# A change to a kernel

A Trainium2 kernel in Tile. Each change is traced through the code before it is run; then its result is given, and at the end why.

## The inputs

From the reference program:

~~~python
D_MODEL = 1024
BATCH = 1
SEQ = 1024
DEPTH = 2
N_A = DEPTH // 2
N_B = DEPTH - N_A
CHUNK = 64
LEFT_CHUNKS = 8
BAND = (LEFT_CHUNKS + 1) * CHUNK
PAD = LEFT_CHUNKS * CHUNK
D_RNN = D_MODEL
LRU_BLOCKS = 8
LRU_BW = D_RNN // LRU_BLOCKS
CONV_W = 4
LRU_C = 8.0
N_HEADS = 16
HEAD_DIM = D_MODEL // N_HEADS
MAX_REL = 2 * CHUNK
MIN_REL = -(CHUNK - 1)
NREL = MAX_REL - MIN_REL + 1
D_FF = 4 * D_MODEL
EPS = 1e-6
kernel_name = 'yoco_rglru_chunk_relbias_hybrid'
_drawn_inputs = setup_inputs
def setup_inputs(seed: int = 0) -> dict:
    key = jax.random.key(seed)
    ks = jax.random.split(key, 24)
    f32 = jnp.float32
    def nrm(k, shape, fan_in):
        return jax.random.normal(k, shape, f32) * (fan_in ** -0.5)
    def gain(k, shape):
        return 1.0 + 0.05 * jax.random.normal(k, shape, f32)
    x = jax.random.normal(ks[0], (BATCH, SEQ, D_MODEL), f32)
    a_norm = gain(ks[1], (N_A, D_MODEL))
    a_w_in = nrm(ks[2], (N_A, D_MODEL, 2 * D_RNN), D_MODEL)
    a_conv_w = nrm(ks[3], (N_A, CONV_W, D_RNN), CONV_W)
    a_conv_b = 0.01 * jax.random.normal(ks[4], (N_A, D_RNN), f32)
    a_w_gate = nrm(ks[5], (N_A, LRU_BLOCKS, LRU_BW, 2 * LRU_BW), LRU_BW)
    a_b_gate = 0.01 * jax.random.normal(ks[6], (N_A, LRU_BLOCKS, 2 * LRU_BW), f32)
    u = jax.random.uniform(ks[7], (N_A, D_RNN), f32, 0.9, 0.999)
    base = u ** (1.0 / LRU_C)
    a_lambda = jnp.log(base) - jnp.log1p(-base)
    a_w_out = nrm(ks[8], (N_A, D_RNN, D_MODEL), D_RNN)
    kv_norm = gain(ks[9], (D_MODEL,))
    w_kv = nrm(ks[10], (D_MODEL, 2 * N_HEADS * HEAD_DIM), D_MODEL)
    k_norm = gain(ks[11], (HEAD_DIM,))
    b_norm = gain(ks[12], (N_B, D_MODEL))
    b_w_q = nrm(ks[13], (N_B, D_MODEL, N_HEADS * HEAD_DIM), D_MODEL)
    b_q_norm = gain(ks[14], (N_B, HEAD_DIM))
    b_rel_bias = 0.1 * jax.random.normal(ks[15], (N_B, N_HEADS, NREL), f32)
    b_w_o = nrm(ks[16], (N_B, N_HEADS * HEAD_DIM, D_MODEL), N_HEADS * HEAD_DIM)
    mlp_norm = gain(ks[17], (DEPTH, D_MODEL))
    w_up = nrm(ks[18], (DEPTH, D_MODEL, D_FF), D_MODEL)
    w_down = nrm(ks[19], (DEPTH, D_FF, D_MODEL), D_FF)
    return {'x': x, 'a_norm': a_norm, 'a_w_in': a_w_in, 'a_conv_w': a_conv_w,
            'a_conv_b': a_conv_b, 'a_w_gate': a_w_gate, 'a_b_gate': a_b_gate,
            'a_lambda': a_lambda, 'a_w_out': a_w_out, 'kv_norm': kv_norm, 'w_kv': w_kv,
            'k_norm': k_norm, 'b_norm': b_norm, 'b_w_q': b_w_q, 'b_q_norm': b_q_norm,
            'b_rel_bias': b_rel_bias, 'b_w_o': b_w_o, 'mlp_norm': mlp_norm,
            'w_up': w_up, 'w_down': w_down}
def setup_inputs(seed=0):
    import zlib
    import numpy as np
    out = dict(_drawn_inputs(seed))
    spreads = {}
    factors = {'a_b_gate': 8.0,
     'kv_norm': 5.237,
     'k_norm': 8.0,
     'b_norm': 8.0,
     'b_q_norm': 8.0,
     'b_rel_bias': 8.0}
    for name, (base, spread) in spreads.items():
        noise = np.random.default_rng([zlib.crc32(name.encode()), seed]).standard_normal(out[name].shape)
        drawn = base * np.exp(spread * noise) if base else spread * noise
        out[name] = __import__('jax').numpy.asarray(drawn.astype(out[name].dtype))
    for name, factor in factors.items():
        out[name] = (out[name] * factor).astype(out[name].dtype)
    return out
~~~

## The kernel

This version passes the check below. Parts that the changes do not touch are left out, as marked.

~~~python
# ... lines 1 to 3 stand in the diff
from concourse import mybir
from concourse._compat import with_exitstack
from concourse.masks import make_identity
F32 = mybir.dt.float32
F32R = mybir.dt.float32r
AF = mybir.ActivationFunctionType
ALU = mybir.AluOpType
P = 128
T = 1024
D = 1024
NF = 8
H2 = 512
# ... lines 16 to 33 stand in the diff
    tc: tile.TileContext,
    xT: bass.AP,
    w_in: bass.AP,
    w_gate: bass.AP,
    w_out: bass.AP,
    w_kv: bass.AP,
    w_q: bass.AP,
    w_o: bass.AP,
    w_up: bass.AP,
    w_down: bass.AP,
    vecs: bass.AP,
    hnorm: bass.AP,
    relb: bass.AP,
    outT: bass.AP,
):
    nc = tc.nc
    act, dve, pool, pe = nc.scalar, nc.vector, nc.gpsimd, nc.tensor
    cp = ctx.enter_context(tc.tile_pool(name="cp", bufs=1))
    gp = ctx.enter_context(tc.tile_pool(name="gp", bufs=NG))
    sp = ctx.enter_context(tc.tile_pool(name="sp", bufs=NS))
    wp = ctx.enter_context(tc.tile_pool(name="wp", bufs=3))
    tp = ctx.enter_context(tc.tile_pool(name="tp", bufs=12))
    ps1 = ctx.enter_context(tc.tile_pool(name="ps1", bufs=1, space=bass.MemoryType.PSUM))
    dp = ctx.enter_context(tc.tile_pool(name="dp", bufs=1, space=bass.MemoryType.DRAM))
    cnt = [0]
    ring = [0]
    def nm(s):
        cnt[0] += 1
        return f"{s}_{cnt[0]}"
    def gf(s="g"):
        return gp.tile([P, H2], F32, tag="g", name=nm(s))
    def gr(s="r"):
        return gp.tile([P, H2], F32R, tag="g", name=nm(s))
    def sf(w=H2, s="s"):
        return sp.tile([P, w], F32, tag="s", name=nm(s))
    def tiny():
        return tp.tile([P, 1], F32, tag="t", name=nm("t"))
    def bank(tag=None):
        if tag is None:
            tag = ("pj", "tp", "sc", "pj", "tp", "sc", "po", "sc")[ring[0] % 8]
            ring[0] += 1
        return ps1.tile([P, H2], F32, tag=tag, name=nm(tag), bufs=BANKS[tag])
    def hs(h):
        return slice(h * H2, (h + 1) * H2)
    early = [PIN]
    def dma(dst, src):
        ins = nc.sync.dma_start(dst, src)
        if early[0]:
            early[0] -= 1
            tc.keep_in_program_order(ins)
    vec = cp.tile([P, NVEC, NF], F32, name="vec")
    hn = cp.tile([P, 2], F32, name="hn")
    ones = cp.tile([P, P], F32, name="ones")
    pool.memset(ones, 1.0)
    eps = cp.tile([P, 1], F32, name="eps")
    pool.memset(eps, EPS)
    bdiag = cp.tile([P, P], F32R, name="bdiag")
    pool.memset(bdiag.bitcast(F32), 0.0)
    pool.memset(bdiag.bitcast(F32)[0:64, 0:64], 1.0)
    pool.memset(bdiag.bitcast(F32)[64:128, 64:128], 1.0)
    ident = cp.tile([P, P], F32, name="ident")
    make_identity(nc, ident)
    g_kv, g_q = vec[:, V_KVN, :], vec[:, V_BN, :]
    wlist = [(w_in[NF], None, dve)]
    for n in range(1, NF):
        wlist.append((w_in[NF + n], None, dve if n < 3 else pool))
        if n >= LAG:
            wlist.append((w_in[n - LAG], None, pool))
    wlist += [(w_in[n], None, pool) for n in range(NF - LAG, NF)]
    wlist += [(w_out[j], None, dve) for j in range(NF)]
    def mlp_weights(layer):
        for c in range(NCHUNK):
            for m in range(4):
                wlist.append((w_up[layer, c * 4 + m], None, dve))
            for m in range(4):
# ... lines 109 to 128 stand in the diff
        act.activation(wh, raw, AF.Copy)
# ... lines 130 to 137 stand in the diff
        wh, wl = w
        n = len(xs)
        for k in range(n) if span is None else span:
            xh, xl = xs[k][half]
            pe.matmul(ps, lhsT=wh[:, k0 + k, :], rhs=xh, start=k == 0, stop=False)
            pe.matmul(ps, lhsT=wh[:, k0 + k, :], rhs=xl, start=False, stop=False)
            pe.matmul(ps, lhsT=wl[:, k0 + k, :], rhs=xh, start=False, stop=k == n - 1)
    def split(src, gain=None):
        h = gr("h")
        l = gr("l")
        if gain is None:
            act.activation(h, src, AF.Copy)
            dve.tensor_tensor(l, src, h.bitcast(F32), ALU.subtract)
        else:
            act.activation(h, src, AF.Copy, scale=gain)
            dve.scalar_tensor_tensor(l, src, gain, h.bitcast(F32), ALU.mult, ALU.subtract)
        return h, l
    def lnexp():
        tc.keep_in_program_order(act.preload_act_table_set("natural_log_exp_and_others"))
    def newton(r, ssum, n):
        t = sf()
        act.activation(t, r, AF.Square, scale=(0.5 / n) ** 0.5)
        dve.scalar_tensor_tensor(t, ssum, n * EPS, t, ALU.add, ALU.mult)
        dve.scalar_tensor_tensor(r, t, 1.5, r, ALU.subtract, ALU.mult)
    class Norm:
        def __init__(self):
            self.acc = [None, None]
        def add(self, half, x, eng=dve, sq=None):
            q = gf("acc") if self.acc[half] is None else sf()
            if sq is None:
                act.activation(q, x, AF.Square)
            else:
                sq.tensor_tensor(q, x, x, ALU.mult)
            if self.acc[half] is None:
                self.acc[half] = q
            else:
                eng.tensor_tensor(self.acc[half], self.acc[half], q, ALU.add)
        def rneg(self, half):
            s = bank()
            pe.matmul(s, lhsT=ones, rhs=self.acc[half], start=True, stop=True)
            r = gf("rneg")
            act.activation(r, s, AF.Ln, scale=1.0 / D, bias=eps)
            act.activation(r, r, AF.Exp, scale=-0.5)
            newton(r, s, D)
            return r
    lnexp()
    n1 = Norm()
    R = []
    X = [[None, None] for _ in range(NF)]
    xin = [[None, None] for _ in range(NF)]
    for h in range(2):
        for k in range(NF):
            xt = gf("x")
            dma(xt, xT[k, :, hs(h)])
            xin[k][h] = xt
# ... lines 193 to 203 stand in the diff
        n1.add(1, xin[k][1])
    R.append(n1.rneg(1))
    gq = cp.tile([P, 1], F32, name="gq")
    gk = cp.tile([P, 1], F32, name="gk")
    dve.tensor_scalar(gq, hn[:, 0:1], 0.125, None, ALU.mult)
    dve.tensor_scalar(gk, hn[:, 1:2], -1.0, None, ALU.mult)
    lam = vec[:, V_LAM, :]
    sps = cp.tile([P, NF], F32, name="sps")
    sp4 = cp.tile([P, NF], F32, name="sp4")
    sp8 = cp.tile([P, NF], F32, name="sp8")
    e0 = cp.tile([P, NF], F32, name="e0")
    e1 = cp.tile([P, NF], F32, name="e1")
    e2 = cp.tile([P, NF], F32, name="e2")
    dve.tensor_scalar(e0, lam, -1.0, None, ALU.mult)
    dve.tensor_tensor(e1, e0, lam, ALU.max)
    act.activation(e1, e1, AF.Exp, scale=-1.0)
    dve.tensor_scalar(e2, e1, 2.0, None, ALU.add)
    dve.reciprocal(e2, e2)
    dve.tensor_tensor(e1, e1, e2, ALU.mult)
    dve.tensor_tensor(e2, e1, e1, ALU.mult)
    dve.tensor_scalar(sps, e2, 1.0 / 19, 1.0 / 17, ALU.mult, ALU.add)
    for m in (15, 13, 11, 9, 7, 5, 3, 1):
        dve.tensor_tensor(sps, sps, e2, ALU.mult)
        dve.tensor_scalar(sps, sps, 1.0 / m, None, ALU.add)
    dve.scalar_tensor_tensor(sps, sps, 2.0, e1, ALU.mult, ALU.mult)
    dve.scalar_tensor_tensor(sps, e0, 0.0, sps, ALU.max, ALU.add)
    dve.tensor_scalar(sp4, sps, 4.0, None, ALU.mult)
    dve.tensor_scalar(sp8, sps, -8.0, None, ALU.mult)
    def rec_proj(n):
        w = next_w()
        rec = []
        for h in range(2):
            ps = bank()
            mm3(ps, w, 0, X, h)
            rt = sf(H2 + 3, "rec")
            if h == 0:
                dve.memset(rt[:, 0:3], 0.0)
            else:
                dve.tensor_copy(rt[:, 0:3], rec[0][:, H2 : H2 + 3])
            dve.scalar_tensor_tensor(rt[:, 3:], ps, -1.0, R[h], ALU.mult, ALU.mult)
            rec.append(rt)
        graw = wp.tile([P, 2, P], F32, tag="graw", name=nm("graw"), bufs=1)
        dma(graw, w_gate[:, n, :].rearrange("p (a b) -> p a b", a=2))
        gh = wp.tile([P, 2, P], F32R, tag="gh", name=nm("gh"), bufs=2)
        act.activation(gh, graw, AF.Copy)
        gl = wp.tile([P, 2, P], F32R, tag="gl", name=nm("gl"), bufs=2)
        pool.tensor_tensor(gl, graw, gh.bitcast(F32), ALU.subtract)
        return rec, (gh, gl)
    def conv(n, rec):
        c, cs = [], []
        for h in range(2):
            ct = gf("c")
            act.activation(
                ct, rec[h][:, 0:H2], AF.Identity,
                scale=vec[:, V_CW, n : n + 1], bias=vec[:, V_CB, n : n + 1],
            )
            for k in range(1, 4):
                dve.scalar_tensor_tensor(
                    ct, rec[h][:, k : k + H2], vec[:, V_CW + k, n : n + 1], ct, ALU.mult, ALU.add
                )
            c.append(ct)
            cs.append(split(ct))
        return c, cs
    def gates(n, gw, c, cs):
        r, i, t = [], [], []
        for e, dst, vb in ((0, r, V_BR), (1, i, V_BI)):
            for h in range(2):
                ps = bank()
                mm3(ps, gw, e, [cs], h)
                s = gf("sig")
                act.activation(s, ps, AF.Sigmoid, bias=vec[:, vb, n : n + 1])
                dst.append(s)
        for h in range(2):
            tt = gf("tanh")
            act.activation(tt, r[h], AF.Tanh, scale=sp4[:, n : n + 1])
            t.append(tt)
            pool.tensor_tensor(i[h], i[h], c[h], ALU.mult)
        for h in range(2):
            act.activation(r[h], r[h], AF.Exp, scale=sp8[:, n : n + 1])
        return r, i, t
    def lru(r, i, t):
        u, hh = [], []
        for h in range(2):
            q = gf("q")
            dve.tensor_scalar(r[h], r[h], 1.0, None, ALU.add)
            dve.scalar_tensor_tensor(q, t[h], 1.0, r[h], ALU.add, ALU.mult)
            dve.scalar_tensor_tensor(q, q, 4.0, r[h], ALU.subtract, ALU.mult)
            u.append(q)
        for h in range(2):
            act.activation(t[h], t[h], AF.Sqrt, scale=0.25)
        for h in range(2):
            dve.tensor_scalar(r[h], u[h], -0.5, -1.0, ALU.mult, ALU.add)
            dve.scalar_tensor_tensor(t[h], t[h], -1.0, u[h], ALU.mult, ALU.mult)
            pool.tensor_tensor(t[h], t[h], i[h], ALU.mult)
            ht = u[h]
            dve.tensor_tensor_scan(
                ht, r[h], t[h], 0.0 if h == 0 else hh[0][:, H2 - 1 : H2], ALU.mult, ALU.add
            )
            hh.append(ht)
        return hh
    def gelu_gate(n):
        w = next_w()
        for h in range(2):
            ps = bank()
            mm3(ps, w, 0, X, h)
            g = sf()
            dve.scalar_tensor_tensor(g, ps, -1.0, R[h], ALU.mult, ALU.mult)
            act.activation(g, g, AF.Gelu_apprx_tanh)
            dve.tensor_tensor(g, g, HS[n][h], ALU.mult)
            Y[n][h] = split(g)
    HS = [None] * NF
    Y = [[None, None] for _ in range(NF)]
    prev = None
    for n in range(NF + 1):
        if n < NF:
            rec, gw = rec_proj(n)
        if prev is not None:
            rit = gates(n - 1, *prev)
        if n < NF:
            prev = (gw, *conv(n, rec))
# ... lines 324 to 329 left out
    def out_order(j0):
        full = [(j, h) for j in range(j0, NF - 2) for h in range(2)]
        return full + [(j, h) for h in range(2) for j in range(NF - 2, NF)]
    class Out:
        def __init__(self, resid, mg):
            self.resid, self.mg = resid, mg
            self.norm = Norm()
            self.XR = [[None, None] for _ in range(NF)]
            self.XS = [[None, None] for _ in range(NF)]
            self.rr = [None, None]
        def first(self, ps, j, h):
            xo = sf()
            dma(xo, self.resid[j, :, hs(h)])
            xt = gf("xr")
            dve.tensor_tensor(xt, ps, xo, ALU.add)
            self.XR[j][h] = xt
        def last(self, j, h):
            xt = self.XR[j][h]
            self.norm.add(h, xt)
            g = None if self.mg is None else vec[:, V_MN + self.mg, j : j + 1]
            self.XS[j][h] = split(xt, g)
            if j == NF - 1:
                self.rr[h] = self.norm.rneg(h)
        def whole(self, Z, j0):
            ws = {}
            for j, h in out_order(j0):
                if j not in ws:
                    ws[j] = next_w()
                ps = bank()
                mm3(ps, ws[j], 0, Z, h)
                self.first(ps, j, h)
                self.last(j, h)
    def mlp(o, done):
        for c in range(NCHUNK):
            HID = [[None, None] for _ in range(4)]
            for mp in range(2):
                ws = [next_w() for m in range(2)]
                for h, m in ((0, 0), (0, 1), (1, 0), (1, 1)):
                    ps = bank()
                    mm3(ps, ws[m], 0, o.XS, h)
                    z = sf()
                    dve.scalar_tensor_tensor(z, ps, 0.0, o.rr[h], ALU.max, ALU.mult)
                    hh = gr("hid")
                    act.activation(hh, z, AF.Square)
                    pool.tensor_tensor(z, z, z, ALU.mult)
                    hl = gr("hid")
                    dve.tensor_tensor(hl, z, hh.bitcast(F32), ALU.subtract)
                    HID[2 * mp + m][h] = (hh, hl)
            last = c == NCHUNK - 1
            if last:
                order = [(j, h) for jp in range(2) for h in range(2) for j in (2 * jp, 2 * jp + 1)]
                order += [(j, h) for h in range(2) for j in range(4, 8)]
            else:
                order = [(j, h) for j in range(NF) for h in range(2)]
            ws = {}
            for j, h in order:
                if j // 2 not in ws:
                    ws[j // 2] = next_w()
                ps = bank()
                mm3(ps, ws[j // 2], (j % 2) * 4, HID, h)
                x = o.XR[j][h]
                dve.tensor_tensor(x, ps, x, ALU.add)
                if last:
                    done(j, h, x)
    lnexp()
    o1 = Out(xT, 0)
    o1.whole(Y, 0)
    x2d = dp.tile([NF, P, T], F32, name="x2d")
    od = dp.tile([NF, P, T], F32, name="od")
    o2 = Out(None, None)
    def done1(j, h, x):
        dma(x2d[j, :, hs(h)], x)
        o2.XR[j][h] = x
        o2.last(j, h)
    mlp(o1, done1)
# ... lines 405 to 410 stand in the diff
            self.Q = [[None, None], [None, None]]
# ... lines 412 to 506 stand in the diff
            sc = sf(640, "sc")
            mx = 3e38
            qc = slice((i % 4) * P, (i % 4 + 1) * P)
            for kh in range(2):
# ... lines 511 to 636 stand in the diff
            ps = bank()
            xh, xl = OS[NF - 1][h]
            pe.matmul(ps, lhsT=wl7[0][:, j, :], rhs=xh, start=True, stop=False)
            pe.matmul(ps, lhsT=wl7[0][:, j, :], rhs=xl, start=False, stop=False)
            pe.matmul(ps, lhsT=wl7[1][:, j, :], rhs=xh, start=False, stop=True)
            xt = o3.XR[j][h]
            dve.tensor_tensor(xt, ps, xt, ALU.add)
            o3.last(j, h)
    o3.whole(OS, JP)
    def done2(j, h, x):
        dma(outT[j, :, hs(h)], x)
    mlp(o3, done2)
_NAMES = [
    "xT", "w_in", "w_gate", "w_out", "w_kv", "w_q", "w_o", "w_up", "w_down", "vecs", "hnorm", "relb",
]
def _layout(inp):
    import numpy as np
    f = {k: np.asarray(v) for k, v in inp.items()}
    def blocks(w):
        nb = w.shape[1] // P
        return w.reshape(NF, P, nb, P).transpose(2, 1, 0, 3)
    a = {}
# ... lines 659 to 662 left out
    a["w_kv"] = blocks(f["w_kv"])
    a["w_q"] = blocks(f["b_w_q"][0])
# ... lines 665 to 672 left out
    rows = [f["a_norm"][0]] + [f["a_conv_w"][0][k] for k in range(4)] + [f["a_conv_b"][0]]
    rows += [f["a_b_gate"][0][:, :P].reshape(-1), f["a_b_gate"][0][:, P:].reshape(-1), f["a_lambda"][0]]
    rows += [f["kv_norm"], f["b_norm"][0], f["mlp_norm"][0], f["mlp_norm"][1]]
    a["vecs"] = np.stack([r.reshape(NF, P) for r in rows]).transpose(2, 0, 1)
# ... lines 677 to 680 left out
def kernel(**inputs):
    import numpy as np
    import concourse.bacc as bacc
    from concourse.bass_utils import run_bass_kernel_spmd
# ... lines 685 to 687 left out
    for name in _NAMES:
        a = lay[name]
        arrays[f"in_{name}"] = a
        args.append(
            nc.dram_tensor(f"in_{name}", a.shape, mybir.dt.from_np(a.dtype), kind="ExternalInput").ap()
        )
    args.append(nc.dram_tensor("out_0", (NF, P, T), F32, kind="ExternalOutput").ap())
# ... lines 695 to 699 left out
~~~

## The check

Each version is built for the chip and then run in the instruction-level simulator with its race detector on. The run must end, and the outputs must be finite and agree with the reference within bounds. A version can fail by a data race, a semaphore race, a deadlock, NaN or inf, wrong values, a read of memory that it has not written, or a refusal by the build. The simulator fills memory that was never written with NaN and refuses most reads of bytes that still belong to an earlier tile. Tile gives a tile its slot at its first write; tiles of one tag take their slots in the order in which the code first writes them, while other ready work may be reordered; a deadlock over slots is found when the kernel is built.

## Change 1, to the kernel above

~~~diff
--- before.py
+++ after.py
@@ -1,3 +1,4 @@
+import heapq
 from contextlib import ExitStack
 import concourse.bass as bass
 import concourse.tile as tile
@@ -16,18 +17,92 @@
 NH = 16
 HD = 64
 EPS = 1e-6
-NG = 70
-NS = 10
+NG = 62
+NS = 15
 BANKS = {"pj": 2, "tp": 2, "po": 1, "sc": 3}
 LAG = 3
-DEPTH = 2
 PIN = 22
-HEAD = 0
-JP = 4
+START = 38
+SLACK = 4
+ROWS = 4
+FR = 0.8
+LAT = 0.15
+C_DMA = 2.4
+JP = 2
+RAWS = 2
+AHEAD = 1
+ET = mybir.EngineType
+ENG = ()
 NCHUNK = 8
 MASK = 1e30
 V_AN, V_CW, V_CB, V_BR, V_BI, V_LAM, V_KVN, V_BN, V_MN = 0, 1, 5, 6, 7, 8, 9, 10, 11
 NVEC = 13
+def c_act(n):
+    return 0.05 + n * 0.0009
+def c_dve(n):
+    return 0.07 + n * 0.00105
+def c_pool(n):
+    return 0.02 + n * 0.0012
+class Plan:
+    def __init__(self):
+        self.now = self.t = 0.0
+        self.queue, self.count, self.busy = [], 0, {}
+    def use(self, engine, cost):
+        self.busy[engine] = max(self.busy.get(engine, 0.0), self.t) + cost
+        return self.busy[engine] + LAT
+    def pe(self, columns):
+        self.now = max(self.now, self.t) + columns / 2400
+        return self.now + LAT
+    def start(self, chain, t=None):
+        self.count += 1
+        heapq.heappush(self.queue, (max(self.t, self.now) if t is None else t, self.count, chain))
+    def flush(self):
+        while self.queue and self.queue[0][0] <= self.now:
+            self.t, _, chain = heapq.heappop(self.queue)
+            y = next(chain, None)
+            if isinstance(y, float):
+                self.start(chain, y)
+            elif y is not None:
+                y.wait(chain)
+    def idle(self):
+        if not self.queue:
+            return False
+        self.now = max(self.now, self.queue[0][0])
+        return True
+class Flag:
+    def __init__(self):
+        self.at, self.waiting = None, []
+    def is_set(self, t):
+        return self.at is not None and self.at <= t
+    def set(self, t):
+        self.at = t
+        for chain in self.waiting:
+            PLAN[0].start(chain, t)
+    def wait(self, chain):
+        if self.at is None:
+            self.waiting.append(chain)
+        else:
+            PLAN[0].start(chain, max(self.at, PLAN[0].t))
+class Sema:
+    def __init__(self, n):
+        self.times, self.waiting = [0.0] * n, []
+    def free(self, t):
+        return bool(self.times) and min(self.times) <= t
+    def take(self):
+        self.times.remove(min(self.times))
+    def release(self, t):
+        if self.waiting:
+            PLAN[0].start(self.waiting.pop(0), t)
+        else:
+            self.times.append(t)
+    def wait(self, chain):
+        if self.times:
+            t = min(self.times)
+            self.times.remove(t)
+            PLAN[0].start(chain, max(t, PLAN[0].t))
+        else:
+            self.waiting.append(chain)
+PLAN = [None]
 @with_exitstack
 def tile_yoco_rglru_chunk_attention(
     ctx: ExitStack,
@@ -109,20 +184,23 @@
                 wlist.append((w_down[layer, c * 4 + m], None, dve))
     mlp_weights(0)
     for t in range(NF):
-        wlist += [(w_q[t], g_q, pool), (w_kv[t], g_kv, pool), (w_kv[NF + t], g_kv, pool)]
+        wlist += [(w_kv[t], g_kv, pool), (w_q[t], g_q, pool), (w_kv[NF + t], g_kv, pool)]
     wlist += [(w_o[j], None, dve) for j in range(JP)]
     wlist.append((w_o[:, :, NF - 1, :].rearrange("j p m -> p j m"), None, dve))
     wlist += [(w_o[j], None, dve) for j in range(JP, NF)]
     mlp_weights(1)
-    ready = []
+    loading, ready = [], []
     fetched = [0]
     def fetch():
         if fetched[0] == len(wlist):
             return
         src, gain, eng = wlist[fetched[0]]
         fetched[0] += 1
-        raw = wp.tile([P, NF, P], F32, tag="raw", name=nm("raw"), bufs=2)
+        raw = wp.tile([P, NF, P], F32, tag="raw", name=nm("raw"), bufs=RAWS)
         dma(raw, src)
+        loading.append((raw, gain, eng))
+    def prep():
+        raw, gain, eng = loading.pop(0)
         if gain is not None:
             pool.tensor_tensor(raw, raw, gain.unsqueeze(2).broadcast_to([P, NF, P]), ALU.mult)
         wh = wp.tile([P, NF, P], F32R, tag="wh", name=nm("wh"))
@@ -130,8 +208,14 @@
         wl = wp.tile([P, NF, P], F32R, tag="wl", name=nm("wl"))
         eng.tensor_tensor(wl, raw, wh.bitcast(F32), ALU.subtract)
         ready.append((wh, wl))
-    def next_w():
-        while len(ready) < 2 and fetched[0] < len(wlist):
+    def next_w(late=False):
+        while len(ready) < (1 if late else 2) and fetched[0] + len(loading) > 0:
+            if not loading:
+                if fetched[0] == len(wlist):
+                    break
+                fetch()
+            prep()
+        while len(loading) < AHEAD and fetched[0] < len(wlist):
             fetch()
         return ready.pop(0)
     def mm3(ps, w, k0, xs, half, span=None):
@@ -193,11 +277,13 @@
             if h == 0 and k == 0:
                 dma(vec, vecs)
                 fetch()
+                prep()
             X[k][h] = split(xt, vec[:, V_AN, k : k + 1])
             if h == 0:
                 n1.add(h, xt, dve, pool)
             if h == 0 and k == NF - 1:
                 fetch()
+                prep()
                 dma(hn, hnorm)
     R.append(n1.rneg(0))
     for k in range(NF):
@@ -405,6 +491,13 @@
     X, R = o2.XS, o2.rr
     EV, OD = slice(0, 64), slice(64, 128)
     SIDES = ((EV, OD), (OD, EV))
+    SLE = pool
+    KEYS, QUERIES, VALUES = range(3)
+    plan = PLAN[0] = Plan()
+    tps = Sema(BANKS["tp"])
+    scs = Sema(BANKS["sc"])
+    pos = Sema(BANKS["po"])
+    rows = Sema(ROWS)
     class Proj:
         def __init__(self, t):
             self.t = t
@@ -412,95 +505,165 @@
             self.K = [[None, None], [None, None]]
             self.KL = [None, None]
             self.VS = [None, None]
-        def normed(self, q, sh, sl, gain):
+            self.made = {(kind, h): Flag() for kind in range(3) for h in range(2)}
+        def values(self, h, ps):
+            q = gf("q")
+            dve.scalar_tensor_tensor(q, ps, -1.0, R[h], ALU.mult, ALU.mult)
+            yield plan.use("dve", c_dve(H2))
+            yield tps
+            pt = bank("tp")
+            for b in range(4):
+                pe.transpose(pt[:, b * P : (b + 1) * P], q[:, b * P : (b + 1) * P], ident)
+            yield plan.pe(8 * P)
+            pv = pt.rearrange("p (b f) -> p b f", b=4)
+            vs = []
+            for e in range(2):
+                st = gr("vs").rearrange("p (b f) -> p b f", b=4)
+                hi, lo = st[:, :, e * 64 : e * 64 + 64], st[:, :, 64 - e * 64 : 128 - e * 64]
+                src = pv[:, :, e * 64 : e * 64 + 64]
+                act.activation(hi, src, AF.Copy)
+                yield plan.use("act", c_act(256))
+                dve.tensor_tensor(lo, src, hi.bitcast(F32), ALU.subtract)
+                last = plan.use("dve", c_dve(256))
+                vs.append(st)
+            tps.release(last)
+            self.VS[h] = vs
+            self.made[VALUES, h].set(last)
+        def normed(self, kind, h, ps):
+            keys = kind == KEYS
+            q = gf("q")
+            dve.scalar_tensor_tensor(q, ps, -1.0, R[h], ALU.mult, ALU.mult)
+            yield plan.use("dve", c_dve(H2))
+            sh = gr("sh")
+            act.activation(sh, q, AF.Square)
+            plan.use("act", c_act(H2))
+            s = sf()
+            pool.tensor_tensor(s, q, q, ALU.mult)
+            yield plan.use("pool", c_pool(2 * H2))
+            sl = gr("sl")
+            SLE.tensor_tensor(sl, s, sh.bitcast(F32), ALU.subtract)
+            yield plan.use("pool", c_pool(2 * H2)) if SLE is pool else plan.use("dve", c_dve(H2))
+            yield tps
             ss = bank("tp")
             pe.matmul(ss, lhsT=bdiag, rhs=sh, start=True, stop=False)
             pe.matmul(ss, lhsT=bdiag, rhs=sl, start=False, stop=True)
+            yield plan.pe(2 * H2)
             r = gf("hr")
             act.activation(r, ss, AF.Ln, scale=1.0 / HD, bias=eps)
+            yield plan.use("act", c_act(H2))
             act.activation(r, r, AF.Exp, scale=-0.5)
-            newton(r, ss, HD)
-            dve.scalar_tensor_tensor(q, q, gain, r, ALU.mult, ALU.mult)
-        def post(self, kind, h, q, sh, sl):
-            if kind == 2:
-                pt = bank("tp")
-                for b in range(4):
-                    pe.transpose(pt[:, b * P : (b + 1) * P], q[:, b * P : (b + 1) * P], ident)
-                pv = pt.rearrange("p (b f) -> p b f", b=4)
-                vs = []
-                for e in range(2):
-                    st = gr("vs").rearrange("p (b f) -> p b f", b=4)
-                    hi, lo = st[:, :, e * 64 : e * 64 + 64], st[:, :, 64 - e * 64 : 128 - e * 64]
-                    src = pv[:, :, e * 64 : e * 64 + 64]
-                    act.activation(hi, src, AF.Copy)
-                    dve.tensor_tensor(lo, src, hi.bitcast(F32), ALU.subtract)
-                    vs.append(st)
-                self.VS[h] = vs
-                return
-            self.normed(q, sh, sl, gk if kind else gq)
+            yield plan.use("act", c_act(H2))
+            x = sf()
+            act.activation(x, r, AF.Square, scale=(0.5 / HD) ** 0.5)
+            yield plan.use("act", c_act(H2))
+            dve.scalar_tensor_tensor(x, ss, HD * EPS, x, ALU.add, ALU.mult)
+            last = plan.use("dve", c_dve(H2))
+            tps.release(last)
+            yield last
+            dve.scalar_tensor_tensor(r, x, 1.5, r, ALU.subtract, ALU.mult)
+            yield plan.use("dve", c_dve(H2))
+            dve.scalar_tensor_tensor(q, q, gk if keys else gq, r, ALU.mult, ALU.mult)
+            yield plan.use("dve", c_dve(H2))
             even, odd, low = gr("ev"), gr("od"), gr("lo")
             act.activation(even, q, AF.Copy)
+            yield plan.use("act", c_act(H2))
             dve.tensor_tensor(low, q, even.bitcast(F32), ALU.subtract)
+            yield plan.use("dve", c_dve(H2))
             ev, od, lo = (x.bitcast(F32) for x in (even, odd, low))
             dma(od[OD], ev[OD])
-            dma(od[EV], ev[OD] if kind else lo[OD])
-            dma(ev[OD], ev[EV] if kind else lo[EV])
-            if kind:
+            dma(od[EV], ev[OD] if keys else lo[OD])
+            dma(ev[OD], ev[EV] if keys else lo[EV])
+            if keys:
                 self.KL[h] = low
             for e, st in enumerate((even, odd)):
-                (self.K if kind else self.Q)[e][h] = st
+                (self.K if keys else self.Q)[e][h] = st
+            self.made[kind, h].set(plan.t + C_DMA)
         def steps(self):
-            pending = None
-            for kind in range(3):
-                w = next_w()
+            for kind in (KEYS, QUERIES, VALUES):
+                w = yield from weight()
                 for h in range(2):
                     ps = bank("pj")
-                    for p in range(4):
-                        mm3(ps, w, 0, X, h, range(2 * p, 2 * p + 2))
-                        if p == 2 and pending is not None:
-                            self.post(*pending)
-                        if p < 3:
-                            yield
-                    q = gf("q")
-                    dve.scalar_tensor_tensor(q, ps, -1.0, R[h], ALU.mult, ALU.mult)
-                    sh = sl = None
-                    if kind < 2:
-                        sh = gr("sh")
-                        act.activation(sh, q, AF.Square)
-                        s = sf()
-                        pool.tensor_tensor(s, q, q, ALU.mult)
-                        sl = gr("sl")
-                        pool.tensor_tensor(sl, s, sh.bitcast(F32), ALU.subtract)
-                    pending = (kind, h, q, sh, sl)
-                    yield
-            self.post(*pending)
-            yield
-    def bias_tile(hd):
-        b = sf(640)
+                    for k in range(NF):
+                        mm3(ps, w, 0, X, h, (k,))
+                        plan.pe(3 * H2)
+                        if k == NF - 1:
+                            plan.start(self.values(h, ps) if kind == VALUES else self.normed(kind, h, ps))
+                        yield None
+    def prepare():
+        raw, gain, eng = loading.pop(0)
+        if gain is not None:
+            pool.tensor_tensor(raw, raw, gain.unsqueeze(2).broadcast_to([P, NF, P]), ALU.mult)
+            yield plan.use("pool", 1.9)
+        wh = wp.tile([P, NF, P], F32R, tag="wh", name=nm("wh"))
+        act.activation(wh, raw, AF.Copy)
+        yield plan.use("act", c_act(2 * H2))
+        wl = wp.tile([P, NF, P], F32R, tag="wl", name=nm("wl"))
+        eng.tensor_tensor(wl, raw, wh.bitcast(F32), ALU.subtract)
+        ready.append((wh, wl))
+        coming.pop(0).set(plan.use("pool", c_pool(4 * H2)) if eng is pool else plan.use("dve", c_dve(2 * H2)))
+        fetch()
+    coming = []
+    def weight():
+        if not ready:
+            yield coming[0]
+        w = ready.pop(0)
+        if loading:
+            coming.append(Flag())
+            plan.start(prepare())
+        return w
+    def load_bias(hd):
+        b = biases[hd] = sf(640)
         dma(b, relb[hd])
+        yield plan.t + C_DMA
         pool.tensor_scalar(b, b, -1.0, 1.0, ALU.mult, ALU.mult)
         pool.memset(b[0:64, 576:640], MASK)
         pool.memset(b[64:128, 0:64], MASK)
-        return b
-    class Fill:
-        def __init__(self, gen, total, slots):
-            self.gen, self.total, self.slots = gen, total, slots
-            self.at = self.done = 0
-        def __call__(self):
-            self.at += 1
-            want = self.total * self.at // self.slots
-            while self.done < want and next(self.gen, 0) != 0:
-                self.done += 1
-        def start(self, n):
-            while self.done < n and next(self.gen, 0) != 0:
-                self.done += 1
-        def drain(self):
-            for _ in self.gen:
-                pass
-    def scores(pr, e, h, u, bias, fill):
-        mine = SIDES[e][0]
-        probs = []
-        for i in (4 * h + 2 * u, 4 * h + 2 * u + 1):
+        biased[hd].set(plan.use("pool", 1.0))
+    class Unit:
+        def __init__(self, t, e, h, u):
+            self.t, self.e, self.h, self.u = t, e, h, u
+            self.i0 = i0 = 4 * h + 2 * u
+            full = list(range(max(0, i0 - 3), i0 + 1))
+            self.jobs = [[(kb, qi) for kb in full[g : g + 2] for qi in range(2)] for g in range(0, len(full), 2)]
+            self.jobs.append([(i0 + 1, 1)] + ([(i0 - 4, 0)] if i0 >= 4 else []))
+            self.probs = [None, None]
+            self.prev, self.weighed = None, Flag()
+            self.parts = [None] * len(self.jobs)
+            self.scored = [Flag(), Flag()]
+            self.spread = [Flag() for _ in self.jobs]
+        def run(self):
+            pr = projs[self.t]
+            yield pr.made[QUERIES, self.h]
+            yield pr.made[KEYS, self.h]
+            yield biased[2 * self.t + self.e]
+            for qi in range(2):
+                plan.start(self.score(qi))
+            yield self.scored[0]
+            yield self.scored[1]
+            for x in range(len(self.jobs)):
+                yield tps
+                plan.start(self.turned(x, self.transpose(x)))
+                yield plan.pe(2 * P * len(self.jobs[x]))
+            rows.release(plan.t)
+            if self.prev is not None:
+                yield self.prev.weighed
+            yield pr.made[VALUES, self.h]
+            if self.u == 0:
+                yield pos
+                room["po"] = bank("po")
+            po = room["po"]
+            for x in range(len(self.jobs)):
+                yield self.spread[x]
+                self.weigh(x, po)
+                yield plan.pe(4 * P * len(self.jobs[x]) // (1 if x == len(self.jobs) - 1 else 2))
+            self.weighed.set(plan.t)
+            if self.u == 1:
+                yield from self.leave(po)
+        def score(self, qi):
+            e, i = self.e, self.i0 + qi
+            pr, bias = projs[self.t], biases[2 * self.t + self.e]
+            mine = SIDES[e][0]
+            h = i // 4
             k0 = max(0, i - 4) * P
             k1 = (i + 1) * P
             wdt = k1 - k0
@@ -511,126 +674,164 @@
                 a, b = max(k0, kh * H2), min(k1, (kh + 1) * H2)
                 if a >= b:
                     continue
+                yield scs
                 ps = bank("sc")
                 kc = slice(a - kh * H2, b - kh * H2)
                 pe.matmul(ps[:, kc], lhsT=pr.Q[e][h][:, qc], rhs=pr.K[e][kh][:, kc], start=True, stop=False)
-                pe.matmul(ps[:, kc], lhsT=pr.Q[e][h][mine, qc], rhs=pr.KL[kh][mine, kc], start=False, stop=True)
+                pe.matmul(
+                    ps[:, kc], lhsT=pr.Q[e][h][mine, qc], rhs=pr.KL[kh][mine, kc], start=False, stop=True
+                )
+                yield plan.pe(2 * (b - a))
                 m = tiny()
                 dve.tensor_tensor_reduce(
                     sc[:, a - k0 : b - k0], ps[:, kc], bias[:, 640 - k1 + a : 640 - k1 + b],
                     scale=1.0, scalar=mx, op0=ALU.add, op1=ALU.min, accum_out=m,
                 )
+                last = plan.use("dve", c_dve(b - a))
+                scs.release(last)
                 mx = m
+            yield last
             sm = tiny()
             act.activation(sc[:, :wdt], sc[:, :wdt], AF.Exp, scale=-1.0, bias=mx, accum_out=sm)
+            yield plan.use("act", c_act(wdt) + 0.2)
             dve.reciprocal(sm, sm)
+            yield plan.use("dve", 0.08)
             pool.tensor_scalar(sc[:, :wdt], sc[:, :wdt], sm, 1.0, ALU.mult, ALU.mult)
-            probs.append((i, k0 // P, sc))
-            fill()
-        return probs
-    def spread(probs, u, fill):
-        i0 = probs[0][0]
-        full = list(range(max(0, i0 - 3), i0 + 1))
-        jobs = [[(kb, qi) for kb in full[g : g + 2] for qi in range(2)] for g in range(0, len(full), 2)]
-        edge = [(i0 + 1, 1)] + ([(i0 - 4, 0)] if i0 >= 4 else [])
-        jobs.append(edge)
-        parts = []
-        for job in jobs:
+            self.probs[qi] = (k0 // P, sc)
+            self.scored[qi].set(plan.use("pool", c_pool(wdt)))
+        def transpose(self, x):
             pt = bank("tp")
-            for g, (kb, qi) in enumerate(job):
-                i, kb0, sc = probs[qi]
+            for g, (kb, qi) in enumerate(self.jobs[x]):
+                kb0, sc = self.probs[qi]
                 pe.transpose(pt[:, g * P : (g + 1) * P], sc[:, (kb - kb0) * P : (kb - kb0 + 1) * P], ident)
+            return pt
+        def turned(self, x, pt):
+            job = self.jobs[x]
             n = len(job) * P
+            yield plan.t + n / 1200
             ph, pl = gr("ph"), gr("pl")
             act.activation(ph[:, :n], pt[:, :n], AF.Copy)
+            yield plan.use("act", c_act(n))
             dve.tensor_tensor(pl[:, :n], pt[:, :n], ph[:, :n].bitcast(F32), ALU.subtract)
-            if job is edge:
-                parts += [(kb, ph, pl, g * P, P, u * 256 + qi * P) for g, (kb, qi) in enumerate(job)]
+            last = plan.use("dve", c_dve(n))
+            tps.release(last)
+            c = self.u * 256
+            if x == len(self.jobs) - 1:
+                part = [(kb, ph, pl, g * P, P, c + qi * P) for g, (kb, qi) in enumerate(job)]
             else:
-                parts += [(job[g][0], ph, pl, g * P, 256, u * 256) for g in range(0, len(job), 2)]
-        fill()
-        return parts
-    def weigh(pr, e, po, parts):
-        for x, (kb, ph, pl, off, wid, col) in enumerate(parts):
-            st = pr.VS[kb // 4][e][:, kb % 4, :]
-            last = x == len(parts) - 1
-            pe.matmul(po[:, col : col + wid], lhsT=st, rhs=ph[:, off : off + wid], start=x == 0, stop=False)
-            pe.matmul(po[:, col : col + wid], lhsT=st, rhs=pl[:, off : off + wid], start=False, stop=last)
+                part = [(job[g][0], ph, pl, g * P, 256, c) for g in range(0, len(job), 2)]
+            self.parts[x] = part
+            self.spread[x].set(last)
+        def weigh(self, x, po):
+            vs = projs[self.t].VS
+            final = x == len(self.jobs) - 1
+            for y, (kb, ph, pl, off, wid, col) in enumerate(self.parts[x]):
+                st = vs[kb // 4][self.e][:, kb % 4, :]
+                out = po[:, col : col + wid]
+                pe.matmul(out, lhsT=st, rhs=ph[:, off : off + wid], start=x == 0 and y == 0, stop=False)
+                pe.matmul(out, lhsT=st, rhs=pl[:, off : off + wid], start=False, stop=final)
+        def leave(self, po):
+            t, e, h = self.t, self.e, self.h
+            mine, other = SIDES[e]
+            if e == 0:
+                room[h] = gf("o")
+            o = room[h]
+            tmp = sf()
+            act.activation(tmp[mine], po[other], AF.Copy)
+            yield plan.use("act", c_act(H2))
+            dve.tensor_tensor(o[mine], po[mine], tmp[mine], ALU.add)
+            last = plan.use("dve", c_dve(H2))
+            pos.release(last)
+            yield last
+            if e == 1:
+                if t < NF - 2:
+                    dma(od[t, :, hs(h)], o)
+                else:
+                    yield from self.halves(t, h, o)
+        def halves(self, k, h, o):
+            hi, lo = gr("h"), gr("l")
+            act.activation(hi, o, AF.Copy)
+            yield plan.use("act", c_act(H2))
+            dve.tensor_tensor(lo, o, hi.bitcast(F32), ALU.subtract)
+            OS[k][h] = (hi, lo)
+            split_o[k, h].set(plan.use("dve", c_dve(H2)))
+        def reload(self, k, h):
+            ot = sf()
+            dma(ot, od[k, :, hs(h)])
+            yield plan.t + C_DMA
+            yield from self.halves(k, h, ot)
     o3 = Out(x2d, 1)
     OS = [[None, None] for _ in range(NF)]
+    split_o = {(k, h): Flag() for k in range(NF) for h in range(2)}
+    projs = []
+    room = {}
+    biases = {}
+    biased = [Flag() for _ in range(NH)]
+    units = [Unit(t, e, h, u) for t in range(NF) for e in range(2) for h in range(2) for u in range(2)]
+    for a, b in zip(units, units[1:]):
+        b.prev = a
     def wo_steps():
-        for j in range(JP):
-            w = next_w()
-            for h in range(2):
+        ws = []
+        for _ in range(JP):
+            w = yield from weight()
+            ws.append(w)
+        for h in range(2):
+            for j, (wh, wl) in enumerate(ws):
                 ps = bank("pj")
-                for p in range(4):
-                    wh, wl = w
-                    for k in range(2 * p, min(2 * p + 2, NF - 1)):
-                        xh, xl = OS[k][h]
-                        pe.matmul(ps, lhsT=wh[:, k, :], rhs=xh, start=k == 0, stop=False)
-                        pe.matmul(ps, lhsT=wh[:, k, :], rhs=xl, start=False, stop=False)
-                        pe.matmul(ps, lhsT=wl[:, k, :], rhs=xh, start=False, stop=k == NF - 2)
-                    if p < 3:
-                        yield
-                o3.first(ps, j, h)
-                yield
-    def reload(k):
-        for h in range(2):
-            ot = sf()
-            dma(ot, od[k, :, hs(h)])
-            OS[k][h] = split(ot)
-    projs = [Proj(0)]
-    for _ in projs[0].steps():
-        pass
-    units = [(t, e, h, u) for t in range(NF) for e in range(2) for h in range(2) for u in range(2)]
-    biases = {0: bias_tile(0)}
-    def fresh(t):
-        if t < NF - 1:
-            projs.append(Proj(t + 1))
-            return Fill(projs[t + 1].steps(), 25, 22)
-        return Fill(wo_steps(), 8 * JP, 24)
-    fill = fresh(0)
-    ahead = []
-    def look(x):
-        if x >= len(units):
-            return
-        t, e, h, u = units[x]
-        if (h, u) == (0, 0) and 2 * t + e + 1 < NH:
-            biases[2 * t + e + 1] = bias_tile(2 * t + e + 1)
-        ahead.append(scores(projs[t], e, h, u, biases[2 * t + e], fill if x >= DEPTH else lambda: None))
-    fill.start(HEAD)
-    for x in range(DEPTH):
-        look(x)
-    o = po = None
-    for x, (t, e, h, u) in enumerate(units):
-        if (e, h, u) == (0, 0, 0):
-            o = [gf("o") for _ in range(2)]
-        if x + DEPTH < len(units) and x > 0:
-            if units[x + DEPTH][0] != units[x + DEPTH - 1][0]:
-                fill.drain()
-                if units[x + DEPTH][0] < NF - 1:
-                    fill = fresh(units[x + DEPTH][0])
-                else:
-                    for k in range(NF - 2):
-                        reload(k)
-        if (e, h, u) == (0, 0, 0) and t == NF - 1:
-            fill = fresh(t)
-        look(x + DEPTH)
-        parts = spread(ahead.pop(0), u, fill)
-        if u == 0:
-            po = bank("po")
-        weigh(projs[t], e, po, parts)
-        if u == 1:
-            mine, other = SIDES[e]
-            tmp = sf()
-            act.activation(tmp[mine], po[other], AF.Copy)
-            dve.tensor_tensor(o[h][mine], po[mine], tmp[mine], ALU.add)
-            if e == 1:
-                if t < NF - 2:
-                    dma(od[t, :, hs(h)], o[h])
-                else:
-                    OS[t][h] = split(o[h])
-    fill.drain()
+                for k in range(NF - 1):
+                    if (h, j) == (0, JP - 1) and k < NF - 2:
+                        plan.start(units[0].reload(k, 1))
+                    yield split_o[k, h]
+                    xh, xl = OS[k][h]
+                    pe.matmul(ps, lhsT=wh[:, k, :], rhs=xh, start=k == 0, stop=False)
+                    pe.matmul(ps, lhsT=wh[:, k, :], rhs=xl, start=False, stop=False)
+                    pe.matmul(ps, lhsT=wl[:, k, :], rhs=xh, start=False, stop=k == NF - 2)
+                    plan.pe(3 * H2)
+                    if k == NF - 2:
+                        o3.first(ps, j, h)
+                        plan.use("dve", c_dve(H2))
+                    yield None
+    def filling():
+        for t in range(NF):
+            projs.append(Proj(t))
+            n = 0
+            for y in projs[t].steps():
+                if y is None:
+                    n += 1
+                    if t == NF - 1 and 0 <= n - 5 * NF - 2 < NF - 2:
+                        plan.start(units[0].reload(n - 5 * NF - 2, 0))
+                yield y
+        yield from wo_steps()
+    fill = filling()
+    total = 8 * 6 * NF + 2 * JP * (NF - 1)
+    cost = [1.0 if n.h else FR for n in units]
+    due = [START]
+    for c in cost:
+        due.append(due[-1] + (total - START) * c / sum(cost))
+    filled = begun = 0
+    blocked = None
+    with tc.manual_schedule(engines=set(ENG)) if ENG else ExitStack():
+        plan.start(load_bias(0))
+        while True:
+            plan.flush()
+            if begun < len(units) and filled >= due[begun] and rows.free(plan.now):
+                n = units[begun]
+                begun += 1
+                rows.take()
+                if (n.h, n.u) == (0, 0) and 2 * n.t + n.e + 1 < NH:
+                    plan.start(load_bias(2 * n.t + n.e + 1))
+                plan.start(n.run())
+                continue
+            if fill is not None and (begun == len(units) or filled < due[begun] + SLACK):
+                if blocked is None or blocked.is_set(plan.now):
+                    blocked = next(fill, True)
+                    if blocked is None:
+                        filled += 1
+                    elif blocked is True:
+                        fill = blocked = None
+                    continue
+            if not plan.idle():
+                break
     wl7 = next_w()
     for j in range(JP):
         for h in range(2):
~~~

### Trace

1. The diff, hunk by hunk.
- Imports and constants: `heapq`; `NG` 70 to 62 (slots of tag "g"), `NS` 10 to 15 (tag "s"), `JP` 4 to 2, and new `ROWS`, `START`, `SLACK`, `RAWS`, `AHEAD`.
- Host classes `Plan`, `Flag`, `Sema`, which order emission only.
- `wlist` order becomes K, Q, V per t; `fetch` is split into `fetch` and `prep`; `next_w` changes; x loading calls both.
- The attention part becomes generators: `Proj`, `weight`, `load_bias`, `Unit`, `wo_steps`, `filling`. They touch tags g, s, t, raw, wh, wl, the banks pj, tp, sc, po, and DRAM `od`.
- A driver loop replaces the unit loop. `mlp`, `Out` and `split` stay as text, but allocate from the resized pools.

2. SBUF space. Tag "g" is `[P, H2]` fp32, 2048 bytes per partition, so 8 fewer slots free 16384 bytes. Tag "s" is sized by its widest tile, 640 floats or 2560 bytes, so 5 more slots add 12800. Raw stays at 2 slots. The total shrinks by 3584 bytes, so space cannot be the refusal.

3. Weight order. The list now gives `(w_kv[t], g_kv)`, `(w_q[t], g_q)`, `(w_kv[NF + t], g_kv)`, and `steps` walks `(KEYS, QUERIES, VALUES)`. Then come w_o[0], w_o[1], the packed column block, and w_o[2..7]. `wo_steps` takes `JP` = 2, `wl7 = next_w()` takes the third, and `o3.whole(OS, JP)` starts at j = 2. Each consumer receives its own weight.

4. `weight`. On entry one weight is ready and one is loading, because `next_w` preps to 2, pops one, and fetches up to `AHEAD` = 1. The first call pops and starts `prepare`, with one `Flag` in `coming`. If the second call finds nothing ready, it yields `coming[0]`, which exists. `prepare` appends to `ready`, sets the flag and fetches again in one resumption, so the bookkeeping holds.

5. Is a unit begun before its projection exists? `total` = 8·48 + 28 = 412. The costs sum to 32·1.8 = 57.6, so a unit of cost 1 takes 374/57.6 = 6.49 steps, and eight units take 46.75. Unit 0 begins at 38 (Proj 0 from step 0), unit 8 at 84.75 (Proj 1 from 48), unit 56 at 365 (Proj 7 from 336). `projs[self.t]` always exists.

6. Is `od` read before it is written? `reload(5, 0)` starts at filled = 336 + 47 = 383. The last unit of t = 5 begins near 312, eleven or so units earlier, with at most four rows held. Its `dma(od[t, ...])` is emitted first by the plan, and Tile orders the read after it.

7. PSUM. `Sema` counts match `BANKS` for tp 2, sc 3, po 1. In `weigh`, `start` is true once per unit, at x = y = 0, width 256. The Trainium skill (the PSUM page) says a first matmul clears bits, not data, over the bank; so u = 1 starting leaves the finished columns 0..255 of u = 0 intact. `self.prev.weighed` keeps the two groups from being open together. This is sound.

8. Do 62 slots of "g" suffice in `mlp`, whose text is unchanged? Tiles of tag g live during a chunk that is not the last:
- `o.XS`: `split` makes `gr("h")` and `gr("l")`, 8 j × 2 h × 2 = 32; every later chunk's up projection reads them.
- `o.XR`: `xt = gf("xr")`, 8 × 2 = 16; each chunk adds into them.
- `o.rr`: `gf("rneg")`, 2; later chunks read them.
- `HID`: `hh = gr("hid")` and `hl = gr("hid")`, 4 × 2 × 2 = 16.

That is 66 at the point where all hidden tiles of a chunk are written. The old `NG` = 70 held it with 4 to spare; 62 leaves 62 − 50 = 12 for HID.

9. Can HID drain before all 16 are written? Run chunk 0. The write order is m 0,1 at h 0, m 0,1 at h 1, m 2,3 at h 0, m 2,3 at h 1. The first six pairs take the 12 slots. The seventh, `HID[2][1]`, finds none. A HID tile at h = 1 is released only after the down matmuls at h = 1, each of which sums over m = 0..3 and needs `HID[2][1]`. A HID tile at h = 0 is released only after all eight j at h = 0.

10. Could reordering run those eight h = 0 down products ahead? Down weights come as four wh/wl tiles, `ws[j // 2]`, with `wp` at 3 slots. The fourth, for j = 6 and 7, can only enter when an earlier one is released, and `ws[0]` is also read by (0, 1) and (1, 1) at h = 1, as `ws[1]` and `ws[2]` are by theirs. Those wait for `HID[2][1]`. So j = 6, 7 at h = 0 cannot run and no h = 0 hidden tile is freed. The bank rotation blocks it too: tiles of one PSUM tag are first written in code order, and h = 1 outputs stand between the h = 0 ones.

11. Could one of the other 50 be freed? XS is read by chunks 1 to 7, whose hidden tiles of the same tag stand behind `HID[2][1]` in first-write order. XR is read and written by each chunk's adds at both halves, through chunk 7. `rr` is read by every `z`. None is freed. The cycle is: `HID[2][1]` waits for a slot; every slot waits on work that needs `HID[2][1]`.

12. Remaining places. In `gelu_gate` at n = 7, X 32 + R 2 + Y 28 + HS 2 = 64 also exceeds 62, yet the matmuls that release X need no g slot, so that place drains. In attention, X 32, R 2 and one projection's 14 make 48, and older K, Q and V tiles leave as the next arrive; an exact peak was not formed.

13. Weighing. The planner, weights, PSUM groups and DRAM order hold as far as followed. The slot shortage in `mlp(o1, done1)`, chunk 0, needs 66 where 62 exist and does not depend on the schedule. It should be met as a slot deadlock while the kernel is built, before any simulation.

Verdict before the run: it deadlocks (chance of passing: 5 in 100).

### Result

The version deadlocked.

~~~text
DeadlockException: Deadlock detected!
Tile hid_551_2849 (needed by I-2850, InstActivation from kernel.py::459) is waiting for a slot of tag 'g' of pool 'gp' (bufs=62); all of that tag's slots are held by h_394_2001, h_400_2036, h_409_2078, h_415_2114, h_424_2156, h_430_2192, h_439_2234, h_445_2270, h_454_2312, h_460_2348, h_469_2390, h_475_2426, h_484_2468, h_493_2510, h_502_2555, h_508_2591, hid_521_2645, hid_522_2648, hid_525_2677, hid_526_2680, hid_529_2709, hid_530_2712, hid_533_2741, hid_534_2744, hid_543_2785, hid_544_2788, hid_547_2817, hid_548_2820, l_395_2002, l_401_2037, l_410_2079, l_416_2115, l_425_2157, l_431_2193, l_ [cut]
Tile wh_571_3010 (needed by I-3011, InstActivation from kernel.py::207) is waiting for a slot of tag 'wh' of pool 'wp' (bufs=3); all of that tag's slots are held by wh_538_2752, wh_557_2886, wh_564_2948.
Tile raw_580_3076 (needed by I-3077, InstDMACopy from kernel.py::155) is waiting for a slot of tag 'raw' of pool 'wp' (bufs=2); all of that tag's slots are held by raw_566_2952, raw_573_3014.
Tile sc_577_3058 (needed by I-3059, InstMatmult from kernel.py::226) is waiting for a slot of tag 'sc' of pool 'ps1' (bufs=3); all of that tag's slots are held by sc_561_2906, sc_563_2934, sc_575_3030.
If the tiles on a line above must be live at the same time, raise bufs= for their tag or give some of them another tag.
  line 896, in kernel: with tile.TileContext(nc) as tc:
~~~

## Trying a fix

Steps 8 to 11 found it: `hid_551_2849` is the seventh `hh`, and the cut list shows the twelve earlier `hid` tiles, `hid_521_2645` to `hid_548_2820`, holding slots. `NG = 62` must supply 66; taking two slots from `NS` pays for four more within the old space.

~~~diff
--- before.py
+++ after.py
@@ -18,6 +18,6 @@
 HD = 64
 EPS = 1e-6
-NG = 62
-NS = 15
+NG = 66
+NS = 13
 BANKS = {"pj": 2, "tp": 2, "po": 1, "sc": 3}
 LAG = 3
~~~

Sixty-six slots hold the fifty standing tiles and sixteen hidden ones, with none spare. Space is 66·2048 + 13·2560 = 168448 bytes, below the old 168960. The new risk is tag "s" in attention: four units hold at most eight score rows, beside up to three bias tiles, which leaves two for `normed`, `leave` and `reload`. Units should seldom all be full together. The generator schedule may still hide another fault. Chance of passing: 72 in 100.

The patched version stopped with an error in the simulator.

~~~text
RuntimeError: I-7539: start=False matmul into po_1284_7519 outside an open accumulation group in that PSUM bank (none started, already stopped, or the data belongs to another group): missing start=True?
~~~

### A second try, on top of the first

The first fault is gone: the build no longer deadlocks over tag "g", and a fault behind it shows. The message names a `start=False` matmul into `po_1284_7519` with no open group. In `weigh`, `start` is true only at x = 0, y = 0, but `stop=final` holds for every entry of the last job. For i0 >= 4 that job is `[(i0 + 1, 1), (i0 - 4, 0)]`. Entry y = 0 stops the group with its `pl` product; entry y = 1 then issues its `ph` product with `start=False` after the stop. The removed `weigh` stopped once, at `x == len(parts) - 1` of a flat list. The new nested loop lost that. Only the last `pl` product may stop. The other printed groups, in `rneg`, `normed`, `score`, `mm3`, `wo_steps` and the `wl7` loop, each stop once.

~~~diff
--- before.py
+++ after.py
@@ -730,5 +730,6 @@
                 out = po[:, col : col + wid]
                 pe.matmul(out, lhsT=st, rhs=ph[:, off : off + wid], start=x == 0 and y == 0, stop=False)
-                pe.matmul(out, lhsT=st, rhs=pl[:, off : off + wid], start=False, stop=final)
+                stop = final and y == len(self.parts[x]) - 1
+                pe.matmul(out, lhsT=st, rhs=pl[:, off : off + wid], start=False, stop=stop)
         def leave(self, po):
             t, e, h = self.t, self.e, self.h
~~~

Every unit now opens one group and closes it at its last product, for edge jobs of one entry and of two. `weighed` is still set after that product, so u = 1 starts only on a closed group. No tile, byte or instruction is added, and the first patch has passed slot allocation. What remains is the unrun part of the simulation: the order of reads and writes in `od`, and the final values. Chance of passing: 87 in 100.

The patched version passed the check.

The run confirms that 66 slots of tag "g", 13 of tag "s" and a single stop per group satisfy the check; the patched version was not run on a chip. The first patch cures the slot deadlock; the second only meets the simulator's rule on the stop of a group. Together they give back four of the eight slots cut from "g" and two of the five added to "s"; the planner stays. `NS = 13` was not tested alone. Half of each `HID` pair could go to tag "s" instead, untried.

## Why change 1 failed

The live tiles of a tag cannot exceed its `bufs`, in any phase, when no holder can leave before the waiting tile is written. The counts come from `mlp` and `Out`, whose text the change leaves alone; `NG = 70` protected them before.

The second fault is separate. To the simulator an accumulation group is open from its `start=True` product to its `stop=True` product, so a stop condition must pick out one product, in the inner loop as well as in the outer. The flat list of parts gave that before the change. The Trainium skill (the PSUM page) says that the last-matmul flag has no observable effect on hardware; the bits stay set until the next first matmul there. So the early stop would not have altered the sums by itself, and the second patch only quiets the check.

On a chip. The build stops while the instructions are being ordered, so no program exists and nothing reaches a chip.

The trace in hindsight. The forecast was right. Steps 8 and 9 decided it, and step 10 foresaw the fourth down weight stuck behind three; all three hold. The opening of step 12, on `gelu_gate`, rests partly on left-out lines, since the loop calling it is not wholly printed; the result settles it, because the tiles held belong to the later `mlp`. Step 7 called the PSUM groups sound after looking at `start` and the order of units, but not at `stop`; the first try's run showed otherwise by the simulator's rule. Step 13 repeated the claim. The peak that step 12 did not form was no obstacle with 66 and 13 slots. With 62 and 15 it stays open, since that build ended first. The claims of steps 4 to 6 met no objection in the patched version.

To carry over. When a change lowers `bufs` of a tag shared by several phases, recount the tiles live together in every phase that uses the tag, including phases whose text is unchanged. Then ask whether any holder can be released without the tile that is waiting. When a flat loop over one accumulation group becomes a nested one, recheck the stop condition as well as the start.
